# A change to a kernel

A Trainium2 kernel in Tile. Each change is traced through the code before it is run; then its result is given, and at the end why.

## The inputs

From the reference program:

~~~python
D_MODEL = 2048
BATCH = 1
SEQ = 256
DEPTH = 2
GRID_W = 64
CTX_LEN = 256
N_MIXERS = 2
N_RET_LAYERS = (DEPTH + 1) // 2
N_ATTN_LAYERS = DEPTH // 2
RET_HEADS = 8
RET_DK = D_MODEL // RET_HEADS
RET_DV = 2 * RET_DK
RET_CHUNK = 128
RET_QK_W = RET_HEADS * RET_DK
RET_V_W = RET_HEADS * RET_DV
RET_IN = 2 * RET_QK_W + 2 * RET_V_W
ATTN_HEADS = 16
ATTN_KV_HEADS = 4
ATTN_HEAD_DIM = D_MODEL // ATTN_HEADS
ATTN_GROUP = ATTN_HEADS // ATTN_KV_HEADS
WINDOW = 128
ATTN_BLOCK = 128
ATTN_Q_W = ATTN_HEADS * ATTN_HEAD_DIM
ATTN_KV_W = ATTN_KV_HEADS * ATTN_HEAD_DIM
ATTN_IN = 2 * ATTN_Q_W + 2 * ATTN_KV_W
ROPE_BASE = 10000.0
EPS = 1e-6
NEG_INF = -1e30
DEPTH_2 = 1
MEM_LEN = 256
HEAD_DIM = 128
MOBA_HEADS = 8
MOBA_BLOCK = 256
MOBA_TOPK = 3
MOBA_Q_CHUNK = 16
DIL_CONFIGS = ((128, 1), (512, 4), (2048, 16))
DIL_HEADS_PER_GROUP = 4
MEM_HEADS = 4
MEM_HEAD_DIM = 256
ROPE_THETA = 10000.0
RMS_EPS = 1e-6
NEG = -1e30
N_BRANCH = 3
W_A = MOBA_HEADS * HEAD_DIM
def setup_inputs(seed=0):
    out = dict(first_inputs(seed))
    for name, value in second_inputs(seed + 1).items():
        if name != "x":
            out[name + "_2"] = value
    return out
def setup_inputs(seed=0):
    import zlib
    import numpy as np
    out = dict(_drawn_inputs(seed))
    spreads = {}
    factors = {'ada_b': 5.337,
     'ret_norm_gain': 2.804,
     'attn_q_gain': 8.0,
     'attn_k_gain': 8.0,
     'attn_sink': 8.0,
     'norm_in_g_2': 6.421,
     'norm_mem_g_2': 8.0}
    for name, (base, spread) in spreads.items():
        noise = np.random.default_rng([zlib.crc32(name.encode()), seed]).standard_normal(out[name].shape)
        drawn = base * np.exp(spread * noise) if base else spread * noise
        out[name] = __import__('jax').numpy.asarray(drawn.astype(out[name].dtype))
    for name, factor in factors.items():
        out[name] = (out[name] * factor).astype(out[name].dtype)
    return out
~~~

## The kernel

This version passes the check below. Parts that the changes do not touch are left out, as marked.

~~~python
from collections import deque
from contextlib import ExitStack
import numpy as np
import concourse.bass as bass
import concourse.tile as tile
from concourse import mybir
from concourse._compat import with_exitstack
F16 = mybir.dt.float16
F32 = mybir.dt.float32
F32R = mybir.dt.float32r
AF = mybir.ActivationFunctionType
ALU = mybir.AluOpType
AX = mybir.AxisListType
P = 128
LOOK = 3
L2 = 3
DEEP0 = 0
E0 = 100000
O_POS = 7
D = 2048
NT = 256
KT = D // P
EPS = 1e-6
NEG = -1e30
C_ID = 0
C_RROPE = 128
C_AROPE = C_RROPE + 1024
C_SROPE = C_AROPE + 512
C_MWIN = C_SROPE + 512
C_MCAUS = C_MWIN + 512
C_MDIL = C_MCAUS + 512
C_END = C_MDIL + 3 * 512
def _angles(n2, pos):
    inv = np.float32(10000.0) ** (-np.arange(n2, dtype=np.float32) / np.float32(n2))
    return pos.astype(np.float32)[:, None] * inv[None, :].astype(np.float32)
def _constants():
    f = np.float32
    cst = np.zeros((P, C_END), f)
    cst[:, C_ID : C_ID + P] = np.eye(P, dtype=f)
    n = np.arange(NT)
    row, col = n // 64, n % 64
    rr = np.zeros((P, 2, 2, NT), f)
    for t, pos in enumerate((row, col)):
        a = _angles(64, pos).T
        c, s = np.cos(a).astype(f), np.sin(a).astype(f)
# ... lines 46 to 48 left out
    ar = np.zeros((P, 2, NT), f)
    for t, pos in enumerate((row, col)):
        a = _angles(32, pos).T
        c, s = np.cos(a).astype(f), np.sin(a).astype(f)
# ... lines 53 to 62 left out
    def mask(ok):
        return np.where(ok, f(0), f(NEG)).astype(f).reshape(P, -1)
    cst[:, C_MWIN : C_MWIN + 512] = mask(np.abs(d) <= 128)
    cst[:, C_MCAUS : C_MCAUS + 512] = mask(d >= 0)
    for g, (w, r) in enumerate(((128, 1), (512, 4), (2048, 16))):
        o = C_MDIL + g * 512
        cst[:, o : o + 512] = mask((d >= 0) & (d <= w) & (d % r == 0))
# ... lines 70 to 75 left out
    def __init__(self, W, r0, cols):
        self.W, self.r0, self.cols = W, r0, cols
        self.raw = None
        self.busy = True
class Step:
    def __init__(self, units, product, fn):
        self.units, self.product, self.fn = units, product, fn
        self.pre, self.post = [], []
        self.rate = 1
        self.w = None
@with_exitstack
def kernel_body(ctx: ExitStack, tc: tile.TileContext, A: dict, out: bass.AP, tap=None, stop=None):
    nc = tc.nc
    V, S, PE, G, SY = nc.vector, nc.scalar, nc.tensor, nc.gpsimd, nc.sync
    cp = ctx.enter_context(tc.tile_pool(name="cp", bufs=1))
    rg = ctx.enter_context(tc.tile_pool(name="rg", bufs=1))
    tp = ctx.enter_context(tc.tile_pool(name="tp", bufs=1))
    wp = ctx.enter_context(tc.tile_pool(name="wp", bufs=3))
    ps_g = ctx.enter_context(tc.tile_pool(name="ps_g", bufs=8, space=bass.MemoryType.PSUM))
    dp = ctx.enter_context(tc.tile_pool(name="dp", bufs=1, space=bass.MemoryType.DRAM))
    ctx.enter_context(tc.manual_schedule())
    cnt = [0]
    def nm(s):
        cnt[0] += 1
        return f"{s}_{cnt[0]}"
    def reg(i, shape, dt=F32):
        return rg.tile([P] + list(shape), dt, tag=f"c{i}", name=nm(f"c{i}"))
    def et(shape=(512,), dt=F32):
        return tp.tile([P] + list(shape), dt, tag="e", name=nm("e"), bufs=4)
    def bt(shape=(512,), dt=F32):
        return tp.tile([P] + list(shape), dt, tag="b", name=nm("b"), bufs=5)
    def rrt(shape, dt=F32):
        return tp.tile([P] + list(shape), dt, tag="rr", name=nm("rr"))
    def iot_(shape, dt=F32):
        return tp.tile([P] + list(shape), dt, tag="io", name=nm("io"))
    def st(shape):
        return tp.tile([P] + list(shape), F32, tag="s", name=nm("s"), bufs=12)
    def pg(shape=(512,)):
        return ps_g.tile([P] + list(shape), F32, tag="g", name=nm("g"))
    def pa(shape=(512,)):
        return ps_g.tile([P] + list(shape), F32, tag="g", name=nm("a"))
    def const(shape, name, dt=F32):
        return cp.tile([P] + list(shape), dt, tag=name, name=name)
    def f32(ap):
        return ap.bitcast(F32)
    def split(src, H, L):
        S.copy(H, src)
        V.tensor_sub(L, src, f32(H))
    def mm3(ps, a, b, start, stop):
        PE.matmul(ps, a[0], b[0], start=start, stop=False)
        PE.matmul(ps, a[0], b[1], start=False, stop=False)
        PE.matmul(ps, a[1], b[0], start=False, stop=stop)
    bgq = deque()
    steps = []
    def pump(n):
        while n and bgq:
            try:
                next(bgq[0])
                n -= 1
            except StopIteration:
                bgq.popleft()
    def drain():
        while bgq:
            pump(1)
    flags = set()
    def drain_until(flag):
        while flag not in flags:
            pump(1)
    def raw_tile(k):
        return wp.tile([P, 2, 512], F32, tag=f"raw{k}", name=nm("raw"), bufs=1)
    def ada_unit(W, r0, c0, fn):
        steps.append(Step([Unit(W, r0 + r, [(c0, 512)]) for r in (0, 256)], False, fn))
    def gemm(W, units, cols, mode, prov, done, nt=2, interleave=None, each=None, narrow=False):
        box = {}
        mine = []
        nm_ = 4 if mode == "B" else nt
        nk = 4 * len(units)
        pack = 2 if mode == "B" and narrow else 1
        def make(hs, u, half):
            def fn(wH, wL):
                if hs == 0:
                    box["ps"] = []
                for m in range(nm_):
                    if hs == 0:
                        if pack == 1:
                            box["ps"].append(pg())
                        elif m % 2 == 0:
                            bank = pg([2, NT])
                            box["ps"] += [bank[:, 0], bank[:, 1]]
                    ps = box["ps"][m]
                    head, tail = m % pack == 0, m % pack == pack - 1
                    for q in range(2):
                        kt = 4 * u + 2 * half + q
                        first = hs == 0 and q == 0
                        last = hs * 2 + q == nk - 1
                        if mode == "B":
                            w = (wH[:, q, m * P : m * P + P], wL[:, q, m * P : m * P + P])
                            pieces = prov(kt)
                            for H, L, o, n in pieces:
                                mm3(ps[:, o : o + n], w, (H, L), first and head and o == 0, last and tail and o == pieces[-1][2])
                        else:
                            mm3(ps, prov(kt, m), (wH[:, q], wL[:, q]), first, last)
                if hs * 2 + 2 == nk:
                    done(box["ps"])
            return fn
        hs = 0
        for u in units:
            for half in range(2):
                s = Step([Unit(W, u * 512 + half * 256, cols)], True, make(hs, u, half))
                steps.append(s)
                mine.append(s)
                hs += 1
                if each:
                    each()
            if interleave:
                interleave()
        return mine
    ident = const([P], "ident")
    v1 = bt([P])
    v2 = bt([P])
    v3 = bt([P])
    def rows(t, r0, ap, n, eng=G):
        eng.dma_start(t[r0 : r0 + n, :], ap.rearrange("(r p) -> r p", p=P))
# ... lines 199 to 247 left out
    def gen_vectors():
        tv2 = pa([2, P])
        PE.transpose(tv2[:, 0, 0:98], v2[0:98, :], ident[0:98, 0:98])
        PE.transpose(tv2[:, 1, 0:80], v3[0:80, :], ident[0:80, 0:80])
        V.tensor_copy(vec2, tv2[:, 0, 0:98])
        V.tensor_copy(vec1[:, 16:96], tv2[:, 1, 0:80])
        yield
# ... lines 255 to 257 left out
        V.tensor_tensor(a0, a0, lg, op=ALU.max)
        S.activation(a0, a0, AF.Exp, scale=-1.0)
        V.tensor_scalar(a1, a0, 2.0, None, op0=ALU.add)
        V.reciprocal(a1, a1)
        V.tensor_tensor(a0, a0, a1, op=ALU.mult)
        V.tensor_tensor(a1, a0, a0, op=ALU.mult)
# ... lines 264 to 267 left out
        V.tensor_tensor(a2, a2, a0, op=ALU.mult)
        V.tensor_scalar(a3, lg, 0.0, None, op0=ALU.min)
        V.scalar_tensor_tensor(lg, a2, -2.0, a3, op0=ALU.mult, op1=ALU.add)
        yield
    mods = [[const([KT, 2], f"mod{l}{j}") for j in range(3)] for l in range(2)]
    def ada_fin(l, c, m):
        which, f0 = c // 4, (c % 4) * 4
        b0 = l * 48 + c * 4
        dst = mods[l][which][:, f0 : f0 + 4, :]
        bias = adab[:, b0 : b0 + 4].unsqueeze(2).to_broadcast([P, 4, 2])
        if which == 1:
            gb = ngain[:, l * 16 + f0 : l * 16 + f0 + 4].unsqueeze(2).to_broadcast([P, 4, 2])
            V.tensor_tensor(m, m, bias, op=ALU.add)
            V.scalar_tensor_tensor(dst, m, 1.0, gb, op0=ALU.add, op1=ALU.mult)
        else:
            V.tensor_tensor(dst, m, bias, op=ALU.add)
    def ada_vec(l, c):
        W = A["ada_w"][l]
# ... lines 286 to 301 left out
        def fin():
            yield
            m = st([4, 2])
            for i in range(2):
                ps = pa([4, P])
                for f in range(4):
                    PE.transpose(ps[:, f], R["acc"][:, i, f * P : f * P + P], ident)
                V.tensor_reduce(m[:, :, i], ps, axis=AX.X, op=ALU.add)
            ada_fin(l, c, m)
            flags.add(f"ada{l}{c}")
            yield
        return [half(u) for u in range(8)]
    def ada_chunk(l, c):
        box = {}
        W = A["ada_w"][l]
# ... lines 317 to 332 left out
        def fin():
            e = et()
            S.copy(e, box["ps"])
            yield
            yield
            t = pa([4, 4, 32])
            for f in range(4):
                PE.transpose(t[:, f], e[:, f * P : f * P + P], ident)
            m = st([4, 2])
            V.tensor_reduce(m, t[:, :, :, 0:2].rearrange("p f j i -> p f i j"), axis=AX.X, op=ALU.add)
            ada_fin(l, c, m)
        return [lambda u=u: ada_unit(W, u * 512, c * 512, unit(u)) for u in range(4)]
    mkD = dp.tile([8, P, NT], F32, name="mkD")
    mvD = dp.tile([2, P, 1024], F32, name="mvD")
    xD = dp.tile([4, P, 4, 512], F32, name="xD")
    yD = dp.tile([8, P, 4, 512], F32, name="yD")
    x1D = dp.tile([2, P, 8, NT], F32, name="x1D")
    mH = [reg(12, [8, NT], F32R), reg(13, [8, NT], F32R)]
    mL = [reg(14, [8, NT], F32R), reg(15, [8, NT], F32R)]
    def row_sums(tile_, q):
        for k in range(4):
            j = et()
            S.activation(j, tile_[:, k * 512 : k * 512 + 512], AF.Square, accum_out=q[:, k : k + 1])
    def row_rstd(r, q, n):
        t = st([n])
        V.tensor_reduce(t, q, axis=AX.X, op=ALU.add)
        S.activation(t, t, AF.Sqrt, scale=1.0 / D, bias=epsb)
        V.reciprocal(r, t)
# ... lines 361 to 376 left out
    def mem_T(f):
        ps = pa([NT])
        for t in range(2):
            PE.transpose(ps[:, t * P : t * P + P], nat[t][:, f * P : f * P + P], ident)
        H, L = mH[f // 8][:, f % 8], mL[f // 8][:, f % 8]
        S.activation(H, ps, AF.Copy, scale=memg[:, f : f + 1])
        V.scalar_tensor_tensor(L, ps, memg[:, f : f + 1], f32(H), op0=ALU.mult, op1=ALU.subtract)
    def gen_mem():
        q = const([2, 4], "mq")
        for t in range(2):
            row_sums(nat[t], q[:, t])
            yield
        row_rstd(rcm, q, 2)
        yield
        yield from spread_rows(rbm, rcm, 2)
        yield
# ... lines 393 to 419 left out
        sh, sc, _ = mods[0]
# ... lines 421 to 431 left out
    MK = {}
    def mem_k(c):
        def done(ps):
            if c == 0:
                MK["k"] = reg(4, [8, NT])
            for m in range(4):
                V.tensor_tensor(MK["k"][:, c * 4 + m], ps[m], rbm, op=ALU.mult)
            if c == 1:
                G.dma_start(mkD.rearrange("f p t -> p f t"), MK["k"])
        return dict(
            W=A["w_mem_kv_2"][0], cols=[(c * 512, 512)], mode="B",
            prov=lambda kt: [(mH[kt // 8][:, kt % 8], mL[kt // 8][:, kt % 8], 0, NT)], done=done, narrow=True,
        )
    def mem_v(c):
        def done(ps):
            e = reg(5 if c == 0 else 12, [2, 512])
            for m in range(2):
                S.activation(e[:, m], ps[m], AF.Copy, scale=rcm[:, m : m + 1])
            G.dma_start(mvD[:, :, c * 512 : c * 512 + 512].rearrange("m p c -> p m c"), e)
        return dict(
            W=A["w_mem_kv_2"][0], cols=[(1024 + c * 512, 512)], mode="A",
# ... lines 453 to 461 left out
    def load_rrope():
        R["rope"] = rrt([2, 2, NT])
        G.dma_start(R["rope"].rearrange("p a b c -> p (a b c)"), A["consts"][:, C_RROPE : C_RROPE + 1024])
    def xprov(kt):
        return [(xH[kt // 4][:, kt % 4], xL[kt // 4][:, kt % 4], 0, 512)]
    def xprovA(kt, m):
        return (
            xH[kt // 4][:, kt % 4, m * P : m * P + P],
            xL[kt // 4][:, kt % 4, m * P : m * P + P],
        )
    R = {}
# ... lines 473 to 492 left out
    def ret_v_done(h):
        def done(ps):
            R["vH"] = reg(10, [4, 512], F32R)
            R["vL"] = reg(11, [4, 512], F32R)
            for m in range(4):
                split(ps[m], R["vH"][:, m], R["vL"][:, m])
            if h:
                bgq.append(ret_PV(h))
        return done
    def ret_g_done(h):
        def done(ps):
            sg = R["sg"] = reg(12, [4, 512])
            for m in range(4):
                S.activation(sg[:, m], ps[m], AF.Silu)
            if h:
                bgq.append(ret_Y(h))
        return done
    def ret_S(h):
        qkH, qkL = R["qkH"], R["qkL"]
        E = bt([384])
# ... lines 513 to 519 left out
        V.tensor_tensor(G1, G1, G2, op=ALU.add)
        yield
        PH, PL = R["PH"], R["PL"]
# ... lines 523 to 555 left out
    def sum_bc(acc, n, w, r=None, wait=1):
        aH, aL = bt([w], F32R), bt([w], F32R)
        split(acc, aH, aL)
        for _ in range(wait):
            yield
        ps = pa([w])
        PE.matmul(ps, ones, aH, start=True, stop=False)
        PE.matmul(ps, ones, aL, start=False, stop=True)
        r = bt([w]) if r is None else r
        S.activation(r, ps, AF.Sqrt, scale=1.0 / n, bias=epsb)
        V.reciprocal(r, r)
        return r
    def ret_PV(h):
# ... lines 569 to 571 left out
        for j in range(4):
# ... lines 573 to 593 left out
            if acc is None:
                acc = sq
            else:
                V.tensor_tensor(acc, acc, sq, op=ALU.add)
            yield
        R["r"] = yield from sum_bc(acc, 512, 512)
        yield
    def ret_Y(h):
        o, r, sg = R["o"], R["r"], R["sg"]
        for j in range(4):
            V.scalar_tensor_tensor(o[:, j], o[:, j], retg[:, h * 4 + j : h * 4 + j + 1], r, op0=ALU.mult, op1=ALU.mult)
            V.tensor_tensor(o[:, j], o[:, j], sg[:, j], op=ALU.mult)
            if j % 2:
                yield
        G.dma_start(yD[h], o)
        yield
    def at(step, fn):
        step.pre.append(fn)
    ada0 = [ada_chunk(0, c) for c in range(8)]
    bgq.append(gen_vectors())
    bgq.append(gen_mem())
    def spread(queue):
        def f(n=1):
            for _ in range(n):
                if queue:
                    queue.popleft()()
        return f
    def queue_h(j):
        bgq.append(gen_h(j))
    def x_load(t):
        SY.dma_start(xn[t], A["x" if t < 2 else "ctx"][0, (t % 2) * P : (t % 2) * P + P, :])
    aq = deque(f for c in (4, 0, 5, 1, 6, 2, 7, 3) for f in ada0[c])
    sp = spread(aq)
    mine = []
    for kw in (mem_k(0), mem_k(1), mem_v(0), mem_v(1)):
        mine += gemm(units=range(4), interleave=sp, **kw)
    for t in range(4):
        at(mine[3 + 2 * t], lambda t=t: x_load(t))
    at(mine[15], lambda: bgq.append(gen_x()))
    at(mine[18], lambda: queue_h(0))
    steps[-1].post.append(lambda: queue_h(1))
    part = {}
    def part_out(name, region):
        def done(ps):
            t = part[name] = reg(region, [4, 512])
            for m in range(4):
                S.copy(t[:, m], ps[m])
        return done
    def part_in(name, done):
        def f(ps):
            for m in range(4):
                V.tensor_tensor(ps[m], ps[m], part[name][:, m], op=ALU.add)
            done(ps)
        return f
    def qk_cols(h):
        return [(h * 256, 256), (2048 + h * 256, 256)]
    def v_cols(h):
        return [(4096 + h * 512, 512)]
    def g_cols(h):
        return [(8192 + h * 512, 512)]
# ... lines 654 to 658 left out
    gemm(rW, range(0, 2), v_cols(0), "A", xprovA, part_out("v", 12), nt=4, each=each)
    at(steps[s2], drain)
    gemm(rW, range(0, 2), g_cols(0), "B", xprov, part_out("g", 14), each=each)
    gemm(rW, range(0, 2), qk_cols(0), "B", xprov, part_out("qk", 13), each=each)
    steps[s2 + 10].post.append(lambda: queue_h(2))
    steps[-2].post.append(lambda: (queue_h(3), bgq.append(gen_decay())))
    s3 = len(steps)
    w2_last = steps[-1].units[-1]
    def spill_x():
        for j in range(4):
            G.dma_start(xD[j], xT[j])
    gemm(rW, range(2, 4), v_cols(0), "A", xprovA, part_in("v", ret_v_done(0)), nt=4)
    at(steps[s3], lambda: (drain_until("h2"), spill_x()))
    at(steps[s3 + 2], lambda: (drain_until("h3"), drain(), load_rrope()))
    def ret_alloc():
        R["PH"] = reg(14, [1536], F32R)
        R["PL"] = reg(15, [1536], F32R)
        R["acc"] = raw_tile(5)
        R["ada"] = None
# ... lines 678 to 680 left out
    def sv():
        pos = chunk_pos[0] % 8
        chunk_pos[0] += 1
        if pos < (5 if chunk_pos[0] <= 168 else O_POS) and pos > 0 and adav:
            adav.popleft()()
    sp = spread(adap)
    for h in range(8):
        if h:
            gemm(rW, range(4), qk_cols(h), "B", xprov, ret_qk_done(h), each=sv)
            gemm(rW, range(4), v_cols(h), "A", xprovA, ret_v_done(h), nt=4, each=sv)
            gemm(rW, range(4), g_cols(h), "B", xprov, ret_g_done(h), each=sv)
        else:
            gemm(rW, range(2, 4), g_cols(0), "B", xprov, part_in("g", ret_g_done(0)), interleave=sp)
            gemm(rW, range(2, 4), qk_cols(0), "B", xprov, part_in("qk", ret_qk_done(0)), interleave=sp)
            steps[-1].post.append(ret_alloc)
            acc_first = steps[-1].units[0]
    oW = A["ret_w_out"][0]
    yH, yL = [None] * 4, [None] * 4
    X1 = {}
    ystage = deque()
    def yprov(kt):
        h = (kt // 4) % 4
        return [(yH[h][:, kt % 4], yL[h][:, kt % 4], 0, 512)]
    def y_load(kt):
        e = (rrt if (kt // 2) % 2 == 0 else iot_)([2, 512])
        G.dma_start(e, yD[kt // 4][:, kt % 4 : kt % 4 + 2])
        ystage.append(e)
    def y_split(kt):
        h, j = (kt // 4) % 4, kt % 4
        if j == 0:
            yH[h] = reg(h, [4, 512], F32R)
            yL[h] = reg(4 + h, [4, 512], F32R)
        split(ystage.popleft(), yH[h][:, j : j + 2], yL[h][:, j : j + 2])
    def y_prefetch(base, kt0):
        gem = [s for s in steps if s.product]
        for i in range(8):
            kt = kt0 + 2 * i
            b = gem[gem.index(base) + i - 2]
            at(b, lambda kt=kt: y_split(kt))
            b = gem[gem.index(base) + i - 4]
            b.post.append(lambda kt=kt: y_load(kt))
    def x1_alloc():
        drain()
        X1["l"] = [reg(8, [8, NT]), reg(9, [8, NT])]
        X1["c"] = [reg(10, [8, NT]), reg(11, [8, NT])]
        for q in range(4):
            f0 = (q % 2) * 4
            G.dma_start(X1["l"][q // 2][:, f0 : f0 + 4], xD[q][:, :, 0:NT])
            G.dma_start(X1["c"][q // 2][:, f0 : f0 + 4], xD[q][:, :, NT:512])
    gt0 = mods[0][2]
    def out0_done(c, half):
        def done(ps):
            xs = {k: [X1[k][(c * 4 + m) // 8][:, (c * 4 + m) % 8] for m in range(4)] for k in "lc"}
            def add(i, k, m):
                f = c * 4 + m
                V.scalar_tensor_tensor(
                    xs[k][m], ps[m][:, i * NT : i * NT + NT], gt0[:, f, i : i + 1], xs[k][m], op0=ALU.mult, op1=ALU.add
                )
            def sums(i, k, m):
                a = X1["acc"][:, i]
                if c + m == 0:
                    S.activation(a, xs[k][m], AF.Square)
                else:
                    sq = et([NT])
                    S.activation(sq, xs[k][m], AF.Square)
                    V.tensor_tensor(a, a, sq, op=ALU.add)
            if not half:
                for i, k in enumerate("lc"):
                    for m in range(4):
                        add(i, k, m)
                return
            if c == 0:
                X1["acc"] = bt([2, NT])
            if c == 2:
                h1_alloc()
            if c == 3:
                sqrt_table()
            for m in range(5):
                if m < 4:
                    add(0, "l", m)
                if m > 0:
                    sums(0, "l", m - 1)
            if c == 3:
                h1_sum(0)
            if c == 3:
                h1_rstd(0)
                for kt in (0, 2):
                    h1_make(kt, 0, "l")
            for m in range(4):
                add(1, "c", m)
            for m in range(4):
                sums(1, "c", m)
            if c == 3:
                for i in range(2):
                    G.dma_start(x1D[i], X1["l"][i])
                bgq.append(h1_norm())
        return done
    def sqrt_table():
        d_ = st([1])
        S.activation(d_, epsb, AF.Sqrt)
    for half in range(2):
        for c in range(4):
            mine = gemm(oW, range(4 * half, 4 * half + 4), [(c * 512, 512)], "B", yprov, out0_done(c, half), each=sv)
            if c == 0:
                y_prefetch(mine[0], 16 * half)
                if half == 0:
                    at(mine[6], x1_alloc)
    aW = A["attn_w_in"][0]
    h1 = {}
    SCALE = P ** -0.5
    def h1_alloc():
        h1["r"] = bt([2, NT])
        h1["H"] = {"l": [reg(12, [8, NT], F32R), reg(13, [8, NT], F32R)]}
        h1["L"] = {"l": [reg(14, [8, NT], F32R), reg(15, [8, NT], F32R)]}
    def h1_sum(i):
        h1["ps"] = pa([NT])
        PE.matmul(h1["ps"], f32(ones), X1["acc"][:, i], start=True, stop=True)
    def h1_rstd(i):
        r = h1["r"][:, i]
        S.activation(r, h1["ps"], AF.Sqrt, scale=1.0 / D, bias=epsb)
        V.reciprocal(r, r)
    def h1_make(kt, i, k):
        sh, sc, _ = mods[1]
        j = kt % 8
        H, L = h1["H"][k][kt // 8], h1["L"][k][kt // 8]
        h = et([2, NT])
        V.tensor_tensor(h, X1[k][kt // 8][:, j : j + 2], h1["r"][:, i : i + 1].to_broadcast([P, 2, NT]), op=ALU.mult)
        for q in range(2):
            a, b = sc[:, kt + q, i : i + 1], sh[:, kt + q, i : i + 1]
            S.activation(H[:, j + q], h[:, q], AF.Identity, scale=a, bias=b)
        for q in range(2):
            a, b = sc[:, kt + q, i : i + 1], sh[:, kt + q, i : i + 1]
            V.tensor_scalar(h[:, q], h[:, q], a, b, op0=ALU.mult, op1=ALU.add)
        V.tensor_sub(L[:, j : j + 2], h, f32(H[:, j : j + 2]))
    def h1_norm():
        h1["H"]["c"] = [reg(4, [8, NT], F32R), reg(5, [8, NT], F32R)]
        h1["L"]["c"] = [reg(6, [8, NT], F32R), reg(7, [8, NT], F32R)]
        yield
        yield
        h1_sum(1)
        h1_rstd(1)
        yield
    def h1p(kt):
        return [
            (h1["H"][k][kt // 8][:, kt % 8], h1["L"][k][kt // 8][:, kt % 8], i * NT, NT) for i, k in enumerate("lc")
        ]
    def h1pl(kt):
        return h1p(kt)[:1]
    def h1pA(kt, m):
        k = "lc"[m // 2]
        s = slice((m % 2) * P, (m % 2) * P + P)
        return (h1["H"][k][kt // 8][:, kt % 8, s], h1["L"][k][kt // 8][:, kt % 8, s])
    T = {}
    def rope_sw(dst, src, w):
        for a in range(0, P, 2 * w):
            S.copy(dst[a : a + w], src[a + w : a + 2 * w])
            S.copy(dst[a + w : a + 2 * w], src[a : a + w])
    def at_k_done(ps):
        kr = T["kr"] = reg(9, [4, 512])
        for m in range(4):
            S.copy(kr[:, m], ps[m])
        bgq.append(at_k())
    def at_k():
        kr = T["kr"]
        kH = T["kH"] = reg(0, [4, 512], F32R)
        kL = T["kL"] = reg(1, [4, 512], F32R)
        for m in range(4):
            sq = bt()
            S.activation(sq, kr[:, m], AF.Square)
            r = yield from sum_bc(sq, P, 512, wait=2)
            V.scalar_tensor_tensor(kr[:, m], kr[:, m], kgain, r, op0=ALU.mult, op1=ALU.mult)
            yield
            e = et([2, NT])
            rope_sw(e[:, 0], kr[:, m, 0:NT], 32)
            k = kr[:, m, 0:NT]
            V.tensor_tensor(e[:, 0], e[:, 0], T["rope"][:, 1], op=ALU.mult)
            V.tensor_tensor(k, k, T["rope"][:, 0], op=ALU.mult)
            V.tensor_tensor(k, k, e[:, 0], op=ALU.add)
            split(kr[:, m], kH[:, m], kL[:, m])
            yield
    def at_v_done(ps):
        T["vH"] = reg(2, [4, 512], F32R)
        T["vL"] = reg(3, [4, 512], F32R)
        for m in range(4):
            split(ps[m], T["vH"][:, m], T["vL"][:, m])
        bgq.append(at_core(0))
    def at_q_done(g):
        def done(ps):
            drain()
            if g == 0:
                rm = rrt([2, 2, NT])
                T["rope"], T["mask"] = rm[:, 0], rm[:, 1]
                G.dma_start(T["rope"].rearrange("p a b -> p (a b)"), A["consts"][:, C_AROPE : C_AROPE + 512])
                G.dma_start(T["mask"].rearrange("p a b -> p (a b)"), A["consts"][:, C_MWIN : C_MWIN + 512])
            T["go"] = reg(8, [2, 4, NT])
            qr = T["qr"] = reg(10, [2, 4, NT])
            for m in range(4):
                S.activation(qr[:, 0, m], ps[m][:, 0:NT], AF.Copy, scale=qgain)
                S.activation(qr[:, 1, m], ps[m][:, 0:NT], AF.Square)
            if g:
                bgq.append(at_prep(g))
                bgq.append(at_core(g))
        return done
    def at_prep(g):
        qr = T["qr"]
        yield
        ps = pa([NT])
        for h in range(4):
            PE.matmul(ps[0:32], f32(sel)[:, 32 - h : 64 - h], qr[:, 1, h], start=h == 0, stop=h == 3)
        e = et([NT])
        S.copy(e[0:32], ps[0:32])
        sw = [et([2, NT]), et([2, NT])]
        for i in range(2):
            s = slice(2 * i, 2 * i + 2)
            rope_sw(sw[i], qr[:, 0, s], 32)
        yield
        ps = pa([2, 32])
        for t in range(2):
            PE.transpose(ps[:, t], e[0:32, t * P : t * P + P], ident[0:32, 0:32])
        rq = st([2, 4])
        S.activation(rq, ps[:, :, 0:4], AF.Sqrt, scale=1.0 / P, bias=epsb)
        V.reciprocal(rq, rq)
        V.tensor_scalar(rq, rq, SCALE, None, op0=ALU.mult)
        yield
        qHL = reg(11, [2, 4, NT], F32R)
        for h in range(4):
            w = sw[h // 2][:, h % 2]
            q = qr[:, 0, h]
            G.tensor_tensor(w, w, T["rope"][:, 1], op=ALU.mult)
            G.tensor_tensor(q, q, T["rope"][:, 0], op=ALU.mult)
            G.tensor_tensor(q, q, w, op=ALU.add)
            if h % 2:
                s = slice(h - 1, h + 1)
                split(qr[:, 0, s], qHL[:, 0, s], qHL[:, 1, s])
        yield
        T["q"], T["rq"] = qHL, rq
        yield
    def at_core(g):
        qHL, rq = T["q"], T["rq"]
        yield from attend(
            4,
            lambda h: [(qHL[:, 0, h], qHL[:, 1, h])],
# ... lines 923 to 930 left out
        )
    def masked(s, ps, mask, scale, mx):
        V.tensor_tensor_reduce(s, ps, mask, scale, NEG, op0=ALU.add, op1=ALU.max, accum_out=mx)
    def scaled(s, ps, scale, mx):
        V.tensor_scalar(s, ps, scale, NEG, op0=ALU.mult, op1=ALU.max, accum_out=mx)
    def attend(nh, qf, kf, vf, nk, nd, scale, mask, sink, of, ptreg, d=2):
        sm, mxs, pts = {}, {}, {}
        nkt = nk // P
        if nk == NT:
            ptb = reg(ptreg, [2, 2, nkt, NT], F32R)
            pt2 = [ptb[:, 0], ptb[:, 1]]
        else:
            pt2 = [reg(ptreg, [2, nkt, NT], F32R), reg(ptreg + 1, [2, nkt, NT], F32R)]
        def scores(h):
            mx, mx2 = st([2]), st([2, 2])
            qs, ks = qf(h), kf(h)
            if nk == NT:
                sb, pb = bt([2, NT]), pa([2, NT])
                s, pss = [sb[:, 0], sb[:, 1]], [pb[:, 0], pb[:, 1]]
            else:
                if h % 3 == 2:
                    w = iot_([2, 512])
                    s = [w[:, 0], w[:, 1]]
                else:
                    s = [bt(), bt()]
                pss = [pa(), pa()]
            for i in range(2):
                for e in range(len(qs)):
                    (qh, ql), k = qs[e], ks[e]
                    mm3(pss[i], (qh[:, i * P : i * P + P], ql[:, i * P : i * P + P]), k, e == 0, e == len(qs) - 1)
            for i in range(2):
                if nk > NT:
                    sc = scale(h, i)
                    masked(s[i][:, 0:NT], pss[i][:, 0:NT], mask[:, i], sc, mx2[:, i, 0:1])
                    scaled(s[i][:, NT:nk], pss[i][:, NT:nk], sc, mx2[:, i, 1:2])
                elif mask is None:
                    scaled(s[i], pss[i], scale, mx[:, i : i + 1])
                else:
                    masked(s[i], pss[i], mask[:, i], scale, mx[:, i : i + 1])
            if nk > NT:
                V.tensor_reduce(mx, mx2, axis=AX.X, op=ALU.max)
            nmx = st([2])
            if sink is not None:
                V.tensor_scalar(nmx, mx, sinkb[:, sink(h) : sink(h) + 1], -1.0, op0=ALU.max, op1=ALU.mult)
            else:
                V.tensor_scalar(nmx, mx, -1.0, None, op0=ALU.mult)
            sm[h], mxs[h] = s, nmx
        def softmax(h):
            s, nmx = sm[h], mxs.pop(h)
            sm_, rc = st([2]), st([2])
            for i in range(2):
                S.activation(s[i], s[i], AF.Exp, bias=nmx[:, i : i + 1], accum_out=sm_[:, i : i + 1])
            if sink is not None:
                es = st([2])
                S.activation(es, nmx, AF.Exp, bias=sinkb[:, sink(h) : sink(h) + 1])
                V.tensor_tensor(sm_, sm_, es, op=ALU.add)
            V.reciprocal(rc, sm_)
            for i in range(2):
                V.tensor_scalar(s[i], s[i], rc[:, i : i + 1], None, op0=ALU.mult)
        def transposes(h):
            s = sm.pop(h)
            t = pt2[h % 2]
            for k0 in range(0, nkt, 2):
                ps = pa([2, NT])
                for kk in range(2):
                    for i in range(2):
                        PE.transpose(ps[:, kk, i * P : i * P + P], s[i][:, (k0 + kk) * P : (k0 + kk) * P + P], ident)
                split(ps, t[:, 0, k0 : k0 + 2], t[:, 1, k0 : k0 + 2])
            pts[h] = t
        def values(h):
            t = pts.pop(h)
            ps = pa([2, NT])
            for j in range(nd):
                for k in range(nkt):
                    v = vf(h, k) if nd == 1 else vf(h, k, j)
                    mm3(ps[:, j], v, (t[:, 0, k], t[:, 1, k]), k == 0, k == nkt - 1)
            for j in range(nd):
                S.copy(of(h, j), ps[:, j])
# ... lines 1009 to 1019 left out
    def at_g_done(g):
        def done(ps):
            for m in range(4):
                S.activation(T["go"][:, 0, m], ps[m][:, 0:NT], AF.Silu)
            bgq.append(at_y(g))
        return done
    def at_y(g):
        if g == 0:
            Y1["H"] = [reg(4, [8, NT], F32R), reg(5, [8, NT], F32R)]
            Y1["L"] = [reg(6, [8, NT], F32R), reg(7, [8, NT], F32R)]
        o = T["go"][:, 1]
        for i in range(2):
            s = slice(2 * i, 2 * i + 2)
            V.tensor_tensor(o[:, s], o[:, s], T["go"][:, 0, s], op=ALU.mult)
            f = g * 4 + 2 * i
            split(o[:, s], Y1["H"][f // 8][:, f % 8 : f % 8 + 2], Y1["L"][f // 8][:, f % 8 : f % 8 + 2])
            yield
    def at_g(g):
        gemm(aW, range(4), [(3072 + g * 512, 512)], "B", h1pl, at_g_done(g), narrow=True)
    def at_q(g):
        return gemm(aW, range(4), [(g * 512, 512)], "B", h1pl, at_q_done(g), narrow=True)
    deep = [len(steps) + DEEP0, 0]
    mine = at_q(0)
    mine += gemm(aW, range(4), [(2048, 512)], "B", h1p, at_k_done)
    for i in range(6):
        at(mine[i], lambda kt=4 + 2 * i: h1_make(kt, 0, "l"))
    at(mine[3], drain)
    for i in range(8):
        at(mine[3 + i], lambda kt=2 * i: h1_make(kt, 1, "c"))
    mine[10].post.append(lambda: bgq.append(at_prep(0)))
    gemm(aW, range(4), [(2560, 512)], "A", h1pA, at_v_done, nt=4)
    at_g(0)
    early = [len(steps) + E0, 10**6]
    for g in range(1, 4):
        at_q(g)
        at_g(g)
    X2 = {}
    def y1p(kt):
        return [(Y1["H"][kt // 8][:, kt % 8], Y1["L"][kt // 8][:, kt % 8], 0, NT)]
    gt1 = mods[1][2]
    def out1_done(c):
        def done(ps):
            if c == 0:
                drain()
                X2["T"] = [reg(12, [8, NT]), reg(13, [8, NT])]
                for i in range(2):
                    G.dma_start(X2["T"][i], x1D[i])
                X2["H"] = [reg(0, [8, NT], F32R), reg(1, [8, NT], F32R)]
                X2["L"] = [reg(2, [8, NT], F32R), reg(3, [8, NT], F32R)]
            bgq.append(x2_make(c, ps))
        return done
    def x2_make(c, ps):
        for m in range(5):
            f = c * 4 + m
            if m < 4:
                x = X2["T"][f // 8][:, f % 8]
                V.scalar_tensor_tensor(x, ps[m][:, 0:NT], gt1[:, f, 0:1], x, op0=ALU.mult, op1=ALU.add)
                H, L = X2["H"][f // 8][:, f % 8], X2["L"][f // 8][:, f % 8]
                S.activation(H, x, AF.Copy, scale=ing[:, f : f + 1])
                V.scalar_tensor_tensor(L, x, ing[:, f : f + 1], f32(H), op0=ALU.mult, op1=ALU.subtract)
                sq = bt([NT]) if f == 0 else et([NT])
                S.activation(sq, x, AF.Square)
            if m > 0 and f > 1:
# ... lines 1083 to 1091 left out
    def x2_norm():
        rb = X2["rb"] = cp.tile([P, NT], F32, tag="cT", name="rb2")
        yield
        yield
        r = yield from sum_bc(X2["acc"], D, NT, wait=2)
        V.tensor_copy(rb, r)
        rm = rrt([2, 2, NT])
# ... lines 1099 to 1116 left out
        V.tensor_reduce(r, q, axis=AX.X, op=ALU.add)
        S.activation(r, r, AF.Sqrt, scale=1.0 / D, bias=epsb)
        X2["rc"] = const([2], "rc2")
        V.reciprocal(X2["rc"], r)
        yield
    pW = A["attn_w_out"][0]
    for c in range(4):
        mine = gemm(pW, range(4), [(c * 512, 512)], "B", y1p, out1_done(c), narrow=True)
        if c == 0:
            at(mine[6], drain)
    bW = A["w_in_2"][0]
    def h2p(kt):
        return [(X2["H"][kt // 8][:, kt % 8], X2["L"][kt // 8][:, kt % 8], 0, NT)]
    def h2pA(kt, m):
        s = slice(m * P, m * P + P)
        return (X2["H"][kt // 8][:, kt % 8, s], X2["L"][kt // 8][:, kt % 8, s])
    B = {}
    def rope_done(name, region):
        def done(ps):
            if name == "q":
                drain()
            t = B[name] = reg(region, [2, 4, NT], F32R)
            bgq.appendleft(rope_evac(ps, t))
        return done
    def rope_evac(ps, t):
        es = [None] * 4
        for m in range(6):
# ... lines 1144 to 1150 left out
            if m < 4:
                es[m] = et([2, NT])
                rope_sw(es[m][:, 0], ps[m], 64)
            yield
    def v2_done(name, region, then=None):
        def done(ps):
            t = B[name] = reg(region, [2, 2, 512], F32R)
            for m in range(2):
                H, L = t[:, 0, m], t[:, 1, m]
                rc = X2["rc"][:, m : m + 1]
                S.activation(H, ps[m], AF.Copy, scale=rc)
                V.scalar_tensor_tensor(L, ps[m], rc, f32(H), op0=ALU.mult, op1=ALU.subtract)
            if then:
                then()
        return done
    def gate_done(func, name, then=None):
        def done(ps):
            if func == AF.Sigmoid:
                drain()
            t = B[name] = iot_([4, NT])
            for m in range(4):
                V.tensor_tensor(t[:, m], ps[m][:, 0:NT], X2["rb"], op=ALU.mult)
            for m in range(0, 4, 2):
                S.activation(t[:, m : m + 2], t[:, m : m + 2], func)
            if then:
                then()
        return done
    def load_mask(o):
        m = B["mask"] = X2["mask"]
        G.dma_start(m.rearrange("p a b -> p (a b)"), A["consts"][:, o : o + 512])
    def gen_mul_y(z, oname, H, L):
        o = B[oname]
        for i in range(2):
            s = slice(2 * i, 2 * i + 2)
            V.tensor_tensor(o[:, s], o[:, s], B[z][:, s], op=ALU.mult)
            split(o[:, s], H(s), L(s))
            yield
    DS, DV = [None] * 3, [None] * 3
    DM = const([4, 2, 3], "dilmax")
    def dil_scores(g):
        q, k = B["q"], B["k"]
        load_mask(C_MDIL + g * 512)
        s = DS[g] = reg(6 + g, [4, 2, NT])
        for h in range(4):
            ps = pa([2, NT])
            for i in range(2):
                mm3(ps[:, i], (q[:, 0, h, i * P : i * P + P], q[:, 1, h, i * P : i * P + P]), (k[:, 0, h], k[:, 1, h]), True, True)
            for i in range(2):
                masked(s[:, h, i], ps[:, i], B["mask"][:, i], SCALE, DM[:, h, i, g : g + 1])
            yield
    def dil_core():
        o = B["do"] = reg(11, [4, NT])
        nmx = const([4, 2], "dilneg")
        V.tensor_reduce(nmx, DM, axis=AX.X, op=ALU.max, negate=True)
        def softmax(h):
            sm3 = st([2, 3])
            for g in range(3):
                for i in range(2):
                    s = DS[g][:, h, i]
                    S.activation(s, s, AF.Exp, bias=nmx[:, h, i : i + 1], accum_out=sm3[:, i, g : g + 1])
            sm, rc = st([2]), st([2])
            V.tensor_reduce(sm, sm3, axis=AX.X, op=ALU.add)
            V.reciprocal(rc, sm)
            for g in range(3):
                for i in range(2):
                    V.tensor_scalar(DS[g][:, h, i], DS[g][:, h, i], rc[:, i : i + 1], None, op0=ALU.mult)
        pt = [reg(9, [8, NT], F32R), reg(10, [8, NT], F32R)]
        pl = reg(12, [8, NT], F32R)
        def parts(h, g):
            t, b = pt[h % 2], 4 * (h % 2)
            return t[:, 2 * g : 2 * g + 2], t[:, 6:8] if g == 0 else pl[:, b + 2 * g - 2 : b + 2 * g]
        def transposes(h):
            for g in range(3):
                ps = pa([2, NT])
                for k in range(2):
                    for i in range(2):
                        PE.transpose(ps[:, k, i * P : i * P + P], DS[g][:, h, i, k * P : k * P + P], ident)
                split(ps, *parts(h, g))
        def values(h):
            ps = pa([NT])
            for g in range(3):
                v = DV[g]
                H, L = parts(h, g)
# ... lines 1234 to 1251 left out
    def dil_fin():
        yb = B["yb"] = reg(10, [2, 4, NT], F32R)
        yield from gen_mul_y("zb", "do", lambda s: yb[:, 0, s], lambda s: yb[:, 1, s])
# ... lines 1255 to 1258 left out
        def setv(g=g):
            DV[g] = B[f"v{g}"]
# ... lines 1261 to 1263 left out
    def qm_done(c):
        def done(ps):
            drain()
            t = B["q"] = reg(11, [2, 4, NT], F32R)
            for m in range(4):
                e = et([NT])
                V.tensor_tensor(e, ps[m][:, 0:NT], X2["rb"], op=ALU.mult)
                split(e, t[:, 0, m], t[:, 1, m])
            bgq.append(mem_core(c))
        return done
# ... lines 1274 to 1302 left out
    def mem_fin(c):
        if c == 0:
            B["ymH"], B["ymL"] = reg(8, [8, NT], F32R), reg(9, [8, NT], F32R)
        yield from gen_mul_y(
            "z", "o",
            lambda s: B["ymH"][:, 4 * c + s.start : 4 * c + s.stop],
            lambda s: B["ymL"][:, 4 * c + s.start : 4 * c + s.stop],
        )
# ... lines 1311 to 1329 left out
    def moba_fin(c):
        if c == 0:
            B["yaH"], B["yaL"] = reg(6, [8, NT], F32R), reg(7, [8, NT], F32R)
        yield from gen_mul_y(
            "z", "o",
            lambda s: B["yaH"][:, 4 * c + s.start : 4 * c + s.stop],
            lambda s: B["yaL"][:, 4 * c + s.start : 4 * c + s.stop],
        )
# ... lines 1338 to 1342 left out
    M = {}
    def yap(kt):
        return [(B["yaH"][:, kt], B["yaL"][:, kt], 0, NT)]
    def ybp(kt):
        return [(B["yb"][:, 0, kt], B["yb"][:, 1, kt], 0, NT)]
    def ymp(kt):
        return [(B["ymH"][:, kt], B["ymL"][:, kt], 0, NT)]
# ... lines 1350 to 1364 left out
    def merged(c, acc):
        if c == 0:
            M["H"] = [reg(12, [8, NT], F32R), reg(13, [8, NT], F32R)]
            M["L"] = [reg(14, [8, NT], F32R), reg(15, [8, NT], F32R)]
        yield
        for m in range(0, 4, 2):
            j, s = (c * 4 + m) // 8, slice((c * 4 + m) % 8, (c * 4 + m) % 8 + 2)
            split(acc[:, m : m + 2], M["H"][j][:, s], M["L"][j][:, s])
            yield
# ... lines 1374 to 1382 left out
    def mp(kt, m):
        s = slice(m * P, m * P + P)
        return (M["H"][kt // 8][:, kt % 8, s], M["L"][kt // 8][:, kt % 8, s])
# ... lines 1386 to 1416 left out
    slots = {k: [] for k in list(range(6)) + list(spare)}
# ... lines 1418 to 1420 left out
    def usable(k, n):
        if k == 5 and n >= acc_from and "ada111" not in flags or k in (4, 5) and n >= deep_from:
            return False
        return not any(u.busy for u in slots[k]) and (isinstance(k, int) or spare[k][0] <= n < spare[k][1])
    def fetch(t, us):
        o = 0
        for c0, n in us[0].cols:
            ap = us[0].W[us[0].r0 : us[0].r0 + 256 * len(us), c0 : c0 + n]
            SY.dma_start(t[:, :, o : o + n], ap.rearrange("(k p) c -> p k c", p=P))
            o += n
        for i, u in enumerate(us):
            u.raw = t[:, 2 * i : 2 * i + 2]
# ... lines 1433 to 1453 left out
    def w_tiles(i):
        tags = ("wH", "wL")
        if i >= deep[0]:
            deep[1] += 1
            if deep[1] % 4 == 0:
                return [wp.tile([P, 2, 512], F32R, tag=f"raw{k}", name=nm("w"), bufs=1) for k in (4, 5)]
        return [wp.tile([P, 2, 512], F32R, tag=t, name=nm(t)) for t in tags]
    def split_to(n, last):
        while state[0] < min(n, len(products)):
# ... lines 1463 to 1470 left out
            H, L = w_tiles(s.i)
# ... lines 1472 to 1507 left out
_INS = [
# ... lines 1509 to 1513 left out
_OUTS = [((1, 256, 2048), 'float32')]
def kernel(**inputs):
# ... lines 1516 to 1522 left out
    def add(name, a):
        arrays[f"in_{name}_dram"] = a
        args[name] = nc.dram_tensor(f"in_{name}_dram", a.shape, _mybir.dt.from_np(a.dtype), kind="ExternalInput").ap()
# ... lines 1526 to 1531 left out
    out = nc.dram_tensor("out_0_dram", shape, _mybir.dt.from_np(_np.dtype(dtype)), kind="ExternalOutput").ap()
# ... lines 1533 to 1537 left out
~~~

## The check

Each version is built for the chip and then run in the instruction-level simulator with its race detector on. The run must end, and the outputs must be finite and agree with the reference within bounds. A version can fail by a data race, a semaphore race, a deadlock, NaN or inf, wrong values, a read of memory that it has not written, or a refusal by the build. The simulator fills memory that was never written with NaN and refuses most reads of bytes that still belong to an earlier tile. Tile gives a tile its slot at its first write; tiles of one tag take their slots in the order in which the code first writes them, while other ready work may be reordered; a deadlock over slots is found when the kernel is built.

## Change 1, to the kernel above

~~~diff
--- before.py
+++ after.py
@@ -15,6 +15,7 @@
 LOOK = 3
 L2 = 3
 DEEP0 = 0
+CT0 = 5
 E0 = 100000
 O_POS = 7
 D = 2048
@@ -744,6 +745,17 @@
                     sq = et([NT])
                     S.activation(sq, xs[k][m], AF.Square)
                     V.tensor_tensor(a, a, sq, op=ALU.add)
+            def ctx():
+                for m in range(4):
+                    add(1, "c", m)
+                for m in range(4):
+                    if m % 2 == 0:
+                        yield
+                    sums(1, "c", m)
+                for i in range(2):
+                    G.dma_start(x1D[i], X1["l"][i])
+                yield
+                yield from h1_norm()
             if not half:
                 for i, k in enumerate("lc"):
                     for m in range(4):
@@ -764,16 +776,16 @@
                 h1_sum(0)
             if c == 3:
                 h1_rstd(0)
-                for kt in (0, 2):
-                    h1_make(kt, 0, "l")
-            for m in range(4):
-                add(1, "c", m)
-            for m in range(4):
-                sums(1, "c", m)
-            if c == 3:
-                for i in range(2):
-                    G.dma_start(x1D[i], X1["l"][i])
-                bgq.append(h1_norm())
+                for kt in (0, 2, 4):
+                    h1_scale(kt, 0, "l")
+                    if kt:
+                        h1_split(kt - 2, 0, "l")
+                bgq.append(ctx())
+            else:
+                for m in range(4):
+                    add(1, "c", m)
+                for m in range(4):
+                    sums(1, "c", m)
         return done
     def sqrt_table():
         d_ = st([1])
@@ -799,33 +811,41 @@
         r = h1["r"][:, i]
         S.activation(r, h1["ps"], AF.Sqrt, scale=1.0 / D, bias=epsb)
         V.reciprocal(r, r)
-    def h1_make(kt, i, k):
+    def h1_scale(kt, i, k):
         sh, sc, _ = mods[1]
         j = kt % 8
-        H, L = h1["H"][k][kt // 8], h1["L"][k][kt // 8]
-        h = et([2, NT])
+        h = h1[kt, k] = et([2, NT])
         V.tensor_tensor(h, X1[k][kt // 8][:, j : j + 2], h1["r"][:, i : i + 1].to_broadcast([P, 2, NT]), op=ALU.mult)
         for q in range(2):
             a, b = sc[:, kt + q, i : i + 1], sh[:, kt + q, i : i + 1]
-            S.activation(H[:, j + q], h[:, q], AF.Identity, scale=a, bias=b)
+            S.activation(h1["H"][k][kt // 8][:, j + q], h[:, q], AF.Identity, scale=a, bias=b)
+    def h1_split(kt, i, k):
+        sh, sc, _ = mods[1]
+        j = kt % 8
+        h = h1[kt, k]
         for q in range(2):
             a, b = sc[:, kt + q, i : i + 1], sh[:, kt + q, i : i + 1]
             V.tensor_scalar(h[:, q], h[:, q], a, b, op0=ALU.mult, op1=ALU.add)
-        V.tensor_sub(L[:, j : j + 2], h, f32(H[:, j : j + 2]))
+        V.tensor_sub(h1["L"][k][kt // 8][:, j : j + 2], h, f32(h1["H"][k][kt // 8][:, j : j + 2]))
+    def h1_next(kt, i, k):
+        if kt < KT:
+            h1_scale(kt, i, k)
+        if kt > 0:
+            h1_split(kt - 2, i, k)
     def h1_norm():
         h1["H"]["c"] = [reg(4, [8, NT], F32R), reg(5, [8, NT], F32R)]
         h1["L"]["c"] = [reg(6, [8, NT], F32R), reg(7, [8, NT], F32R)]
         yield
-        yield
         h1_sum(1)
+        yield
         h1_rstd(1)
         yield
-    def h1p(kt):
+    def h1p(kt, ks="lc"):
         return [
-            (h1["H"][k][kt // 8][:, kt % 8], h1["L"][k][kt // 8][:, kt % 8], i * NT, NT) for i, k in enumerate("lc")
+            (h1["H"][k][kt // 8][:, kt % 8], h1["L"][k][kt // 8][:, kt % 8], i * NT, NT) for i, k in enumerate(ks)
         ]
     def h1pl(kt):
-        return h1p(kt)[:1]
+        return h1p(kt, "l")
     def h1pA(kt, m):
         k = "lc"[m // 2]
         s = slice((m % 2) * P, (m % 2) * P + P)
@@ -836,7 +856,7 @@
             S.copy(dst[a : a + w], src[a + w : a + 2 * w])
             S.copy(dst[a + w : a + 2 * w], src[a : a + w])
     def at_k_done(ps):
-        kr = T["kr"] = reg(9, [4, 512])
+        kr = T["kr"] = reg(10, [4, 512])
         for m in range(4):
             S.copy(kr[:, m], ps[m])
         bgq.append(at_k())
@@ -873,7 +893,7 @@
                 G.dma_start(T["rope"].rearrange("p a b -> p (a b)"), A["consts"][:, C_AROPE : C_AROPE + 512])
                 G.dma_start(T["mask"].rearrange("p a b -> p (a b)"), A["consts"][:, C_MWIN : C_MWIN + 512])
             T["go"] = reg(8, [2, 4, NT])
-            qr = T["qr"] = reg(10, [2, 4, NT])
+            qr = T["qr"] = reg(10 if g else 9, [2, 4, NT])
             for m in range(4):
                 S.activation(qr[:, 0, m], ps[m][:, 0:NT], AF.Copy, scale=qgain)
                 S.activation(qr[:, 1, m], ps[m][:, 0:NT], AF.Square)
@@ -1042,11 +1062,11 @@
     mine = at_q(0)
     mine += gemm(aW, range(4), [(2048, 512)], "B", h1p, at_k_done)
     for i in range(6):
-        at(mine[i], lambda kt=4 + 2 * i: h1_make(kt, 0, "l"))
-    at(mine[3], drain)
-    for i in range(8):
-        at(mine[3 + i], lambda kt=2 * i: h1_make(kt, 1, "c"))
-    mine[10].post.append(lambda: bgq.append(at_prep(0)))
+        at(mine[i], lambda kt=6 + 2 * i: h1_next(kt, 0, "l"))
+    at(mine[5], drain)
+    for i in range(9):
+        at(mine[CT0 + i], lambda kt=2 * i: h1_next(kt, 1, "c"))
+    mine[CT0 + 8].post.append(lambda: bgq.append(at_prep(0)))
     gemm(aW, range(4), [(2560, 512)], "A", h1pA, at_v_done, nt=4)
     at_g(0)
     early = [len(steps) + E0, 10**6]
~~~

### Trace

1. The diff, in order.
 - `CT0 = 5` is added.
 - `out0_done` gains a generator `ctx()` holding the context half of chunk 3: the `add(1,...)` reads of the four PSUM banks, the squares through tag `e`, the `x1D` DMAs, then `h1_norm`.
 - For c == 3, `h1_scale` runs for kt 0, 2, 4 and `h1_split` for 0, 2, and `ctx()` is queued. Other c keep the inline code.
 - `h1_make` becomes `h1_scale`, `h1_split` and `h1_next`. The `e` tile is held in `h1[kt, k]`.
 - `h1_norm` has a yield moved between `h1_sum(1)` and `h1_rstd(1)`.
 - `h1p` takes `ks`.
 - `kr` moves from region 9 to 10, and `qr` of g = 0 from 10 to 9.
 - The hooks on `mine` move.

2. Python names. Does anything read `h1["H"]["c"]` too early? That key is set in `h1_norm`, now at the end of `ctx()`. The old `h1p(kt)[:1]` built both entries. The new `h1pl` calls `h1p(kt, "l")`, so mine[0..7] need only "l". `at(mine[5], drain)` runs before the first `h1_next(0, 1, "c")`, as both sit in mine[5].pre in that order. Every printed `h1_make` caller is replaced. `ctx` shadows the exit stack only inside `done`.

3. The "l" operands, by hand. The done of chunk 3 does scale 0, scale 2, split 0, scale 4, split 2. mine[0] does scale 6 and split 4; mine[i] does scale 6+2i and split 4+2i; mine[4] does scale 14 and split 12. mine[5] has kt = 16, so no scale, and split 14. Product step i reads kt 2i and 2i+1. Step 0 needs 0, step 3 needs 6 (split at mine[1]), step 7 needs 14 (split at mine[5]). All are written first.

4. The "c" operands. mine[5+i] calls `h1_next(2i, 1, "c")`: mine[5] scales 0, mine[6] scales 2 and splits 0, mine[12] scales 14 and splits 12, mine[13] splits 14. The k GEMM is mine[8..15], and step 8+j reads kt 2j. Split 2j is at mine[6+j], two steps early; mine[15] needs 14, done at mine[13]. The keys `(kt,"l")` and `(kt,"c")` differ, so no tile is taken for another.

5. Statistics for "c". `ctx()` does four adds, then squares into `X1["acc"][:, 1]`, two per trip, and reaches `h1_sum(1)` only after m = 3. `h1["ps"]` was read by `h1_rstd(0)` in `done` before `h1_sum(1)` replaces it. `h1_rstd(1)` writes `h1["r"][:, 1]`, and the drain at mine[5] places it before the first "c" scale.

6. Tag `e`, four slots. Can the held tiles starve it? At most two h tiles are live: `h1_next` scales the new one, then splits the old. Each `sq` in `sums` is read at once by the `tensor_tensor` that follows. So two h plus a `sq` need three slots. If slots were handed out strictly in turn, a run such as h4, s0, s1, s2, s3 before split 4 would close a cycle. This needs two `sums` trips and the add trip all pumped between two adjacent hooks. `ctx()` yields before each pair and steps carry `rate = 1`; the pump call itself is left out. At one or two trips per step the run is at most one like h4, s0, s1, h6, split 4, inside four slots even in strict turn. At mine[5] the split of 14 precedes the drain, so nothing is held there.

7. The other users of `e`. `at_prep(0)` holds one `e` and two `sw` tiles across yields. It is queued in mine[13].post, after split 14 in mine[13].pre, so no h tile is live. `at_k` is queued behind it in the FIFO `bgq`. Three of four slots at most.

8. PSUM tag `g`, eight banks. Chunk 3's four banks are now read by `ctx()` after `done` returns. Meanwhile come `h1_sum(0)` (one, already read), the narrow q GEMM (two packed banks at mine[0]) and later `h1_sum(1)` (one, after the adds). Four held plus one plus two is seven. The k GEMM wants four at mine[8], after the drain at mine[5] freed the old ones. An ada `fin` queued ahead takes its banks within its own segment. The delayed VectorE reads and the next TensorE writes lie in different banks, as the Trainium skill's PSUM page requires for concurrent access.

9. Tag `b`, five slots. `acc` lives to `h1_sum(1)`, and `r` to the scale of 14 at mine[12]. `ctx()` takes no `b` tile, and `at_k`'s `bt` uses come after mine[15]. Two live tiles cause no wait.

10. Regions. X1 "l" is 8 and 9; X1 "c" is 10 and 11. Region 9 gets `qr` in mine[7]'s done: the last "l" scale is at mine[4], and the `x1D` DMAs in `ctx()` are issued by mine[5]. Would region 10 have been safe for `qr`? No: its "c" half is read through mine[8], which explains the swap. `kr` takes region 10 at mine[15], after that read. `qHL` in region 11 is written after mine[13], past the scale of 14 at mine[12]. For g = 1, `qr` takes region 10 after `drain()` in `at_q_done` has issued `at_k`, the last user of `kr`. The `ptreg` of `at_core` is left out. If it is 9, its first write follows `at_prep(0)`, queued earlier and finished with `qr`. Regions 4 to 7 for "c" follow the last reads of `yL`, because the output GEMMs are already issued.

11. `mods[1]`. Scale 4 now runs in `done`, earlier than before, and reads chunks 1 and 5 of layer 1. From `sv`, 84 units go in the 168 head steps and at most 6 per eight steps after, so at most 126 precede the last eight output steps. The unit order is left out. If the units keep the final chunks last, chunks 1 and 5 are long done.

12. Operands. `h1_split` and `h1_scale` use the same instructions and layouts on SBUF tiles, with ScalarE reading h before VectorE overwrites it; Tile adds that wait. The spare weight windows are left out and decide nothing visible.

13. Weighing. No visible order is broken. The riskiest new access is the e tile held across a step while `ctx()` takes others; the two-per-trip yields and the split of 14 ahead of the drain close it. The forecast is a pass, the remaining doubt being the unseen pump rate and spare windows.

Verdict before the run: it passes the check (chance of passing: 84 in 100).

### Result

The version passed the check.

## Why change 1 passed

A near version deadlocked:

~~~text
DeadlockException: Deadlock detected!
Tile raw_1781_12744 (needed by I-12745, InstDMACopy from kernel.py::1447) is waiting for a slot of tag 'raw3' of pool 'wp' (bufs=1); all of that tag's slots are held by raw_1762_12583.
Tile c10_1778_12731 (needed by I-12732, InstActivation from kernel.py::896) is waiting for a slot of tag 'c10' of pool 'rg' (bufs=1); all of that tag's slots are held by c10_1434_10175.
If the tiles on a line above must be live at the same time, raise bufs= for their tag or give some of them another tag.
  line 1551, in kernel: with _tile.TileContext(nc) as tc:
~~~

From that version to this one:

~~~diff
--- before.py
+++ after.py
@@ -749,6 +749,7 @@
                 for m in range(4):
                     add(1, "c", m)
-                yield
                 for m in range(4):
+                    if m % 2 == 0:
+                        yield
                     sums(1, "c", m)
                 for i in range(2):
@@ -835,4 +836,5 @@
         h1["H"]["c"] = [reg(4, [8, NT], F32R), reg(5, [8, NT], F32R)]
         h1["L"]["c"] = [reg(6, [8, NT], F32R), reg(7, [8, NT], F32R)]
+        yield
         h1_sum(1)
         yield
@@ -855,5 +857,5 @@
             S.copy(dst[a + w : a + 2 * w], src[a : a + w])
     def at_k_done(ps):
-        kr = T["kr"] = reg(9, [4, 512])
+        kr = T["kr"] = reg(10, [4, 512])
         for m in range(4):
             S.copy(kr[:, m], ps[m])
@@ -892,5 +894,5 @@
                 G.dma_start(T["mask"].rearrange("p a b -> p (a b)"), A["consts"][:, C_MWIN : C_MWIN + 512])
             T["go"] = reg(8, [2, 4, NT])
-            qr = T["qr"] = reg(10, [2, 4, NT])
+            qr = T["qr"] = reg(10 if g else 9, [2, 4, NT])
             for m in range(4):
                 S.activation(qr[:, 0, m], ps[m][:, 0:NT], AF.Copy, scale=qgain)
@@ -1065,5 +1067,5 @@
     for i in range(9):
         at(mine[CT0 + i], lambda kt=2 * i: h1_next(kt, 1, "c"))
-    mine[10].post.append(lambda: bgq.append(at_prep(0)))
+    mine[CT0 + 8].post.append(lambda: bgq.append(at_prep(0)))
     gemm(aW, range(4), [(2560, 512)], "A", h1pA, at_v_done, nt=4)
     at_g(0)
~~~

The easiest place to break was region 10. With `CT0 = 5`, `h1_next(2 * i, 1, "c")` sits on mine[5] to mine[13], so the last scale that reads `X1["c"][0]`, kt = 6, is on mine[8]. `at_q_done(0)` runs at the end of mine[7], one step earlier. The line that keeps this right is `qr = T["qr"] = reg(10 if g else 9, [2, 4, NT])`. Region 9 holds `X1["l"][1]`, last scaled at mine[4] and copied to `x1D` by the drain at mine[5]. `kr` takes region 10 only at mine[15].

The near version kept `qr` in region 10. Its message names c10_1778_12731, needed by InstActivation I-12732; by the hunk's numbering that is `S.activation(qr[:, 0, m], ...)`. The holder, c10_1434_10175, is likely `X1["c"][0]`, still to be read at mine[8]. The raw3 line is likely a weight load stalled behind this.

The rule comes from the terms of the check and the message: a tag's slots are handed over in written order, and in a one-slot tag a tile whose remaining reader is written after the next tile's first write blocks it. The kernel before the change used `qr` in region 10 safely because its "c" hooks began at mine[3], putting kt = 6 on mine[6].

On a chip. No chip run of this version is shown, and a pass in the simulator leaves that open.

The trace in hindsight. The forecast was right, and step 10 decided it: it asked whether region 10 would suit `qr`, answered "its "c" half is read through mine[8]", and so named the fault the near version shows. Recounted: "c" scales of 0 to 6 fall on mine[5] to mine[8], the scale of 14 on mine[12], its split on mine[13]; the "l" scale of 14 on mine[4]; at most 84 + 42 = 126 ada units.

Step 6 leaned on the unprinted pump rate, step 10 on the unprinted `ptreg`, step 11 on the unprinted ada order; the pass settles them for this schedule only. No second fault was named.

To carry over. When a hook that reads a one-slot tile moves to a later step, recount its last read against the step where the next tile of that tag is first written; if the read now comes after, and is queued behind that write or waits for work queued behind it, as can happen under `tc.manual_schedule()`, the build deadlocks.
